# A change to a kernel

A Trainium2 kernel in Tile for eight cores. Each change is traced through the code before it is run; then its result is given, and at the end why.

## The inputs

From the reference program:

~~~python
D_MODEL = 1024
BATCH = 1
SEQ = 2048
DEPTH = 1
D_MIX = 2 * D_MODEL
M_WIDTH = D_MIX // 2
M_HEADS = 4
M_HD = M_WIDTH // M_HEADS
M_CHUNK = 64
CONV_K = 4
A_WIDTH = D_MIX - M_WIDTH
A_HEADS = 8
A_VHD = A_WIDTH // A_HEADS
A_QKD = A_VHD // 2
Q_BLOCK = 128
N_BUCKETS = 32
MAX_DIST = 128
EPS = 1e-6
SPLIT_SIZES = (M_WIDTH, M_WIDTH, M_WIDTH, M_WIDTH, M_WIDTH, M_HEADS, M_HEADS,
               A_WIDTH, A_WIDTH, A_WIDTH, A_WIDTH)
D_IN = 5 * M_WIDTH + 2 * M_HEADS + 4 * A_WIDTH
kernel_name = "hymba_mlstm_diffattn_hybrid"
_drawn_inputs = setup_float32
def setup_float32(seed: int = 0) -> dict:
    key = jax.random.key(0)
    ks = jax.random.split(key, 20)
    f32 = jnp.float32
    nrm = lambda k, s: jax.random.normal(k, s, f32)
    return {
        "x": nrm(ks[0], (BATCH, SEQ, D_MODEL)),
        "c": nrm(ks[1], (BATCH, D_MODEL)),
        "norm_w": 1.0 + 0.02 * nrm(ks[2], (DEPTH, D_MODEL)),
        "w_ada": 0.3 * D_MODEL ** -0.5 * nrm(ks[3], (DEPTH, D_MODEL, 3 * D_MODEL)),
        "b_ada": 0.01 * nrm(ks[4], (DEPTH, 3 * D_MODEL)),
        "w_in": D_MODEL ** -0.5 * nrm(ks[5], (DEPTH, D_MODEL, D_IN)),
        "b_i": 0.1 * nrm(ks[6], (DEPTH, M_HEADS)),
        "b_f": jnp.linspace(3.0, 6.0, M_HEADS, dtype=f32)[None, :] + 0.1 * nrm(ks[7], (DEPTH, M_HEADS)),
        "conv_q_w": CONV_K ** -0.5 * nrm(ks[8], (DEPTH, CONV_K, M_WIDTH)),
        "conv_k_w": CONV_K ** -0.5 * nrm(ks[9], (DEPTH, CONV_K, M_WIDTH)),
        "m_norm_w": 1.0 + 0.02 * nrm(ks[10], (DEPTH, M_WIDTH)),
        "lambda_q1": 0.1 * nrm(ks[11], (DEPTH, A_QKD)),
        "lambda_k1": 0.1 * nrm(ks[12], (DEPTH, A_QKD)),
        "lambda_q2": 0.1 * nrm(ks[13], (DEPTH, A_QKD)),
        "lambda_k2": 0.1 * nrm(ks[14], (DEPTH, A_QKD)),
        "a_norm_w": 1.0 + 0.02 * nrm(ks[15], (DEPTH, A_VHD)),
        "rel_bias": 0.5 * nrm(ks[16], (N_BUCKETS, A_HEADS)),
        "w_out": D_MIX ** -0.5 * nrm(ks[17], (DEPTH, D_MIX, D_MODEL)),
        "final_norm_w": 1.0 + 0.02 * nrm(ks[18], (D_MODEL,)),
    }
def setup_float32(seed=0):
    import zlib
    import numpy as np
    out = dict(_drawn_inputs(seed))
    spreads = {}
    factors = {'norm_w': 8.0,
     'b_ada': 8.0,
     'b_i': 200.0,
     'b_f': 2.739,
     'conv_q_w': 4.28,
     'conv_k_w': 4.174,
     'm_norm_w': 150.683,
     'lambda_q1': 6.966,
     'lambda_k1': 8.0,
     'lambda_q2': 8.0,
     'lambda_k2': 8.0,
     'a_norm_w': 120.134,
     'rel_bias': 5.043,
     'final_norm_w': 25.344}
    for name, (base, spread) in spreads.items():
        noise = np.random.default_rng([zlib.crc32(name.encode()), seed]).standard_normal(out[name].shape)
        drawn = base * np.exp(spread * noise) if base else spread * noise
        out[name] = __import__('jax').numpy.asarray(drawn.astype(out[name].dtype))
    for name, factor in factors.items():
        out[name] = (out[name] * factor).astype(out[name].dtype)
    return out
def setup_inputs():
    return {k: jnp.asarray(v).astype(jnp.bfloat16) for k, v in setup_float32(0).items()}
~~~

## The kernel

This version passes the check below.

~~~python
import numpy as np
import ml_dtypes
import concourse.bass as bass
from concourse import mybir
from concourse.kernels.custom_comms.mesh import tile_mesh_allgather_device, tile_mesh_alltoall_device
F32 = mybir.dt.float32
BF = mybir.dt.bfloat16
FH = mybir.dt.float16
AF = mybir.ActivationFunctionType
ALU = mybir.AluOpType
AX = mybir.AxisListType
G8 = [list(range(8))]
LN64 = float(np.log(64.0))
def input_shard_spec():
    c8 = ("core_a", "core_b", "hbm")
    h4 = ("core_a", "core_b")
    return {
        "w_ada": (None, None, c8),
        "b_ada": (None, c8),
        "b_i": (None, h4),
        "b_f": (None, h4),
        "conv_q_w": (None, None, h4),
        "conv_k_w": (None, None, h4),
        "rel_bias": (None, c8),
    }
def _consts():
    ident = np.eye(128, dtype=np.float32)
    tri = np.triu(np.ones((128, 128), np.float32))
    anti = np.ascontiguousarray(ident[::-1])
    mask = np.where(tri > 0, 0.0, -1e30).astype(np.float32)
    n = np.arange(383) - 127
    nn = np.maximum(n, 1).astype(np.float32)
    large = 16 + (np.log(nn / 16.0) / np.log(8.0) * 16).astype(np.int32)
    bucket = np.where(n < 16, np.maximum(n, 0), np.minimum(large, 31))
    oh = np.zeros((33, 383), np.float32)
    for i in range(383):
        if n[i] < 0:
            oh[32, i] = -60000.0
        else:
            oh[bucket[i], i] += 1.0
            oh[31, i] -= 1.0
    pm = np.zeros((8, 128, 8), np.float32)
    for p in range(8):
        for r in range(8):
            if r // 2 == p // 2:
                pm[p, :, r] = 0.5
    return ident, tri, anti, mask, np.ascontiguousarray(oh[:, ::-1]), pm
def kernel(tc, ins, outs):
    nc = tc.nc
    out = outs[0]
    ident_n, tri_n, anti_n, mask_n, oh_n, pm_n = _consts()
    c_f32 = nc.inline_tensor(np.concatenate([ident_n, tri_n], 1), name="c_f32")
    c_bf = nc.inline_tensor(np.concatenate([ident_n, mask_n], 1).astype(ml_dtypes.bfloat16), name="c_bf")
    c_fh = nc.inline_tensor(np.concatenate([ident_n, anti_n], 1).astype(np.float16), name="c_fh")
    c_oh = nc.inline_tensor(oh_n, name="c_oh")
    c_pm = nc.inline_tensor(pm_n, name="c_pm")
    val_d = nc.dram_tensor("val_d", [383], FH, kind="Internal")
    x = ins["x"][0]
    w_in = ins["w_in"][0].rearrange("(k p) n -> p k n", p=128)
    pid = nc.sync.partition_id()
    hid = pid // 2
    from contextlib import ExitStack
    with ExitStack() as es:
        OV = es.enter_context(tc.tile_pool(name="over", bufs=1))
        P = es.enter_context(tc.tile_pool(name="keep", bufs=1))
        R = es.enter_context(tc.tile_pool(name="rot", bufs=2))
        PS = es.enter_context(tc.tile_pool(name="ps", bufs=2, space=bass.MemoryType.PSUM))
        K = 1024
        RB = 56 * K
        RC = 88 * K
        def ov(shape, dt, name, off):
            return OV.tile(shape, dt, name=name, offset=off)
        def sbk():
            return PS.tile([128, 512], F32, name="sbk", tag="sbk", bufs=4)
        def mid():
            return PS.tile([128, 512], F32, name="mid", tag="mid")
        def sm():
            return PS.tile([128, 512], F32, name="sm", tag="sm")
        rows = P.tile([16, 128], BF, name="rows")
        nc.sync.dma_start(out=rows[0:8, :], in_=ins["c"][0].rearrange("(k p) -> k p", p=128))
        nc.sync.dma_start(out=rows[8:16, :], in_=ins["norm_w"][0].rearrange("(k p) -> k p", p=128))
        cf = P.tile([128, 256], F32, name="cf")
        nc.scalar.dma_start(out=cf[:], in_=c_f32[:, :])
        identf, tri = cf[:, 0:128], cf[:, 128:256]
        xo = ov([128, 2, 1024], BF, "xo", RC)
        nc.sync.dma_start(out=xo[:], in_=x[bass.ds(pid * 256, 256), :].rearrange("(a p) d -> p a d", p=128))
        wada = ov([128, 8, 384], BF, "wada", RC + 4 * K)
        nc.sync.dma_start(out=wada[:], in_=ins["w_ada"][0].rearrange("(k p) n -> p k n", p=128))
        bada = P.tile([3, 128], BF, name="bada")
        nc.scalar.dma_start(out=bada[:], in_=ins["b_ada"][0].rearrange("(j p) -> j p", p=128))
        cb = P.tile([128, 256], BF, name="cb")
        nc.scalar.dma_start(out=cb[:], in_=c_bf[:, :])
        identb, maskb = cb[:, 0:128], cb[:, 128:256]
        ch = P.tile([128, 256], FH, name="ch")
        nc.scalar.dma_start(out=ch[:], in_=c_fh[:, :])
        identh, antih = ch[:, 0:128], ch[:, 128:256]
        xt = [ov([128, 4, 1024], BF, f"xt{q}", RB + 8 * K * q) for q in range(4)]
        for q in range(4):
            nc.sync.dma_start(out=xt[q][:], in_=x[512 * q : 512 * q + 512, :].rearrange("(a p) d -> p a d", p=128))
        w = ov([128, 8, 1410], BF, "w", 32 * K)
        A0 = 5128
        for dst, src, n in (
            (0, hid * 256, 256), (256, hid * 256 + 1024, 256),
            (512, pid * 128 + A0, 128), (640, pid * 128 + (A0 + 1024), 128),
            (768, pid * 128 + 2048, 128), (896, pid * 128 + 3072, 128), (1024, pid * 128 + 4096, 128),
            (1152, pid * 128 + (A0 + 2048), 128), (1280, pid * 128 + (A0 + 3072), 128),
            (1408, hid + 5120, 1), (1409, hid + 5124, 1),
        ):
            nc.sync.dma_start(out=w[:, :, dst : dst + n], in_=w_in[:, :, bass.ds(src, n)])
        cw = P.tile([4, 512], BF, name="cw")
        nc.scalar.dma_start(out=cw[:, 0:256], in_=ins["conv_q_w"][0])
        nc.scalar.dma_start(out=cw[:, 256:512], in_=ins["conv_k_w"][0])
        lamr = P.tile([1, 4, 64], BF, name="lamr")
        for i, k in enumerate(("lambda_q1", "lambda_q2", "lambda_k1", "lambda_k2")):
            nc.scalar.dma_start(out=lamr[:, i, :], in_=ins[k][:, :])
        oh = ov([33, 383], F32, "oh", 54 * K + 256)
        nc.scalar.dma_start(out=oh[:], in_=c_oh[:, :])
        rbb = P.tile([32, 1], BF, name="rbb")
        nc.scalar.dma_start(out=rbb[:], in_=ins["rel_bias"][:, :])
        nwr = P.tile([9, 128], BF, name="nwr")
        nc.scalar.dma_start(out=nwr[0:8, :], in_=ins["m_norm_w"][0].rearrange("(k p) -> k p", p=128))
        nc.scalar.dma_start(out=nwr[8:9, :], in_=ins["a_norm_w"][:, :])
        gbr = P.tile([1, 2], BF, name="gbr")
        nc.scalar.dma_start(out=gbr[:, 0:1], in_=ins["b_i"][:, :])
        nc.scalar.dma_start(out=gbr[:, 1:2], in_=ins["b_f"][:, :])
        pmt = P.tile([128, 8], F32, name="pmt")
        nc.sync.dma_start(out=pmt[:], in_=c_pm[bass.ds(pid, 1), :, :].rearrange("a p r -> p (a r)"))
        neghalf = P.tile([128, 64], F32, name="neghalf")
        nc.gpsimd.memset(neghalf[:], -0.5)
        onesr = P.tile([1, 128], F32, name="onesr")
        nc.gpsimd.memset(onesr[:], 1.0)
        ones2 = P.tile([128, 128], F32, name="ones2")
        nc.gpsimd.memset(ones2[:], 1.0)
        thc = P.tile([8, 128], F32, name="thc")
        nc.scalar.activation(out=thc[:], in_=rows[0:8, :], func=AF.Tanh, scale=0.5)
        sc8 = P.tile([16, 128], F32, name="sc8")
        nc.vector.tensor_copy(out=sc8[:], in_=rows[:])
        nc.vector.scalar_tensor_tensor(out=sc8[0:8, :], in0=thc[:], scalar=1.0, in1=rows[0:8, :], op0=ALU.add, op1=ALU.mult)
        pt = sm()
        nc.tensor.transpose(pt[:, 0:16], sc8[:], identf[0:16, 0:16])
        cT = P.tile([128, 8], FH, name="cT")
        nc.scalar.activation(out=cT[:], in_=pt[:, 0:8], func=AF.Copy, scale=0.5)
        nwT = P.tile([128, 8], F32, name="nwT")
        nc.scalar.copy(out=nwT[:], in_=pt[:, 8:16])
        badf = P.tile([3, 128], F32, name="badf")
        nc.vector.tensor_copy(out=badf[:], in_=bada[:])
        pm_ = sm()
        nc.tensor.transpose(pm_[:, 8:11], badf[:], identf[0:3, 0:3])
        bcol = P.tile([128, 3], F32, name="bcol")
        nc.vector.tensor_copy(out=bcol[:], in_=pm_[:, 8:11])
        pm2 = sm()
        for j in range(3):
            for k in range(8):
                nc.tensor.matmul(pm2[:, j : j + 1], wada[:, k, j * 128 : j * 128 + 128], cT[:, k : k + 1], start=(k == 0), stop=(k == 7))
        own = P.tile([128, 5], F32, name="own")
        nc.vector.tensor_tensor(out=own[:, 0:3], in0=pm2[:, 0:3], in1=bcol[:], op=ALU.add)
        ss = P.tile([128, 2], F32, name="ss")
        sqj = ov([128, 1024], BF, "sqj", RC + 10 * K)
        for a in range(2):
            nc.scalar.activation(out=sqj[:], in_=xo[:, a, :], func=AF.Square, accum_out=ss[:, a : a + 1])
        nc.gpsimd.tensor_scalar(out=ss[:], in0=ss[:], scalar1=1.0 / 1024, scalar2=1e-6, op0=ALU.mult, op1=ALU.add)
        nc.gpsimd.tensor_tensor(out=own[:, 3:5], in0=ss[:], in1=neghalf[:, 0:2], op=ALU.pow)
        pr = sm()
        nc.tensor.transpose(pr[0:5, 0:128], own[:], identf)
        agin = P.tile([5, 128], F32, name="agin")
        nc.vector.tensor_copy(out=agin[:], in_=pr[0:5, 0:128])
        agout = ov([5, 8, 128], F32, "agout", RC + 12 * K)
        tile_mesh_allgather_device(tc, agout[:], agin[:], "R p f -> S p R f", replica_groups=G8)
        pg = sm()
        for r in range(8):
            nc.tensor.transpose(pg[:, 5 * r : 5 * r + 5], agout[:, r, :], identf[0:5, 0:5])
        pgv = pg[:, 0:40].rearrange("p (r c) -> p r c", c=5)
        md = P.tile([128, 40], F32, name="md")
        nc.vector.tensor_copy(out=md[:, 0:16].rearrange("p (r c) -> p r c", c=2), in_=pgv[:, :, 3:5])
        nc.vector.tensor_copy(out=md[:, 16:40].rearrange("p (r c) -> p r c", c=3), in_=pgv[:, :, 0:3])
        shiftT = md[:, 16:24]
        gT = P.tile([128, 8], F32, name="gT")
        nc.vector.scalar_tensor_tensor(out=gT[:], in0=md[:, 24:32], scalar=1.0, in1=nwT[:], op0=ALU.add, op1=ALU.mult)
        es.enter_context(tc.manual_schedule(engines={mybir.EngineType.PE}))
        hT = ov([128, 8, 2048], FH, "hT", 0)
        for cch in range(4):
            dg = R.tile([128, 4, 128], FH, name="dgx")
            for t in range(4):
                nc.gpsimd.tensor_scalar(out=dg[:, t, :], in0=identh, scalar1=md[:, 4 * cch + t : 4 * cch + t + 1], scalar2=None, op0=ALU.mult)
            for k in range(8):
                ph = mid()
                for t in range(4):
                    nc.tensor.matmul(ph[:, t * 128 : t * 128 + 128], xt[cch][:, t, k * 128 : k * 128 + 128], dg[:, t, :], start=True, stop=True)
                dst = hT[:, k, cch * 512 : cch * 512 + 512]
                if k % 2:
                    nc.vector.tensor_scalar(out=dst, in0=ph[:], scalar1=gT[:, k : k + 1], scalar2=shiftT[:, k : k + 1], op0=ALU.mult, op1=ALU.add)
                else:
                    nc.scalar.activation(out=dst, in_=ph[:], func=AF.Identity, scale=gT[:, k : k + 1], bias=shiftT[:, k : k + 1])
        pcw = sm()
        pcb = PS.tile([128, 1024], BF, name="pcb", tag="sm")
        for j in range(4):
            nc.tensor.transpose(pcb[:, 4 * j : 4 * j + 4], cw[:, 128 * j : 128 * j + 128], identb[0:4, 0:4])
        nwf = P.tile([9, 128], F32, name="nwf")
        nc.vector.tensor_copy(out=nwf[:], in_=nwr[:])
        nc.tensor.transpose(pcw[:, 16:25], nwf[:], identf[0:9, 0:9])
        lp = P.tile([1, 2, 64], F32, name="lp")
        nc.vector.tensor_tensor(out=lp[:], in0=lamr[:, 0:2, :], in1=lamr[:, 2:4, :], op=ALU.mult)
        ls = P.tile([1, 8], F32, name="ls")
        nc.vector.tensor_reduce(out=ls[:, 0:2], in_=lp[:], axis=AX.X, op=ALU.add)
        nc.scalar.activation(out=ls[:, 2:4], in_=ls[:, 0:2], func=AF.Exp)
        nc.vector.tensor_tensor(out=ls[:, 4:5], in0=ls[:, 3:4], in1=ls[:, 2:3], op=ALU.subtract)
        nc.vector.tensor_scalar(out=ls[:, 4:5], in0=ls[:, 4:5], scalar1=0.2, scalar2=None, op0=ALU.subtract)
        nc.vector.tensor_copy(out=ls[:, 5:7], in_=gbr[:])
        nc.tensor.matmul(pcw[:, 25:28], onesr[:], ls[:, 4:7], start=True, stop=True)
        sconst = P.tile([128, 28], F32, name="sconst")
        nc.vector.tensor_copy(out=sconst[:, 0:16], in_=pcb[:, 0:16])
        nc.vector.tensor_copy(out=sconst[:, 16:28], in_=pcw[:, 16:28])
        lamv = P.tile([128, 2], F32, name="lamv")
        nc.vector.memset(lamv[:], 1.0)
        nc.vector.tensor_copy(out=lamv[:, 1:2], in_=sconst[:, 25:26])
        rbx = P.tile([33, 1], F32, name="rbx")
        nc.vector.memset(rbx[:], 1.0)
        nc.vector.tensor_copy(out=rbx[0:32, :], in_=rbb[:])
        pv = sm()
        nc.tensor.matmul(pv[0:1, 0:383], rbx[:], oh[:], start=True, stop=True)
        vrow = P.tile([1, 383], FH, name="vrow")
        nc.vector.tensor_copy(out=vrow[:], in_=pv[0:1, 0:383])
        nc.scalar.dma_start(out=val_d[:].unsqueeze(0), in_=vrow[:])
        bt = P.tile([128, 256], FH, name="bt")
        nc.scalar.dma_start(out=bt[:], in_=bass.AP(val_d, 0, [[1, 128], [1, 256]]))
        wsc = P.tile([128, 9], F32, name="wsc")
        nc.vector.tensor_scalar(out=wsc[:, 0:8], in0=sconst[:, 16:24], scalar1=0.25, scalar2=None, op0=ALU.mult)
        nc.vector.tensor_scalar(out=wsc[:, 8:9], in0=sconst[:, 24:25], scalar1=0.4, scalar2=None, op0=ALU.mult)
        wo = ov([128, 16, 1024], BF, "wo", RB)
        nc.sync.dma_start(out=wo[:], in_=ins["w_out"][0].rearrange("(k p) n -> p k n", p=128))
        qks, vms = {}, {}
        halo = P.tile([128, 4, 4], BF, name="halo")
        nc.gpsimd.memset(halo[:], 0.0)
        aq = P.tile([128, 2048], FH, name="aq")
        kz = [P.tile([128, 2048], FH, name=f"kz{m}") for m in range(2)]
        nc.gpsimd.memset(kz[0][64:128, :], 0.0)
        nc.gpsimd.memset(kz[1][0:64, :], 0.0)
        va = P.tile([128, 16, 128], FH, name="va")
        gm = P.tile([128, 16, 128], BF, name="gm")
        ga = P.tile([128, 16, 128], BF, name="ga")
        gat = P.tile([128, 16, 2], F32, name="gat")
        dgc = P.tile([128, 16, 128], BF, name="dgc")
        for i in range(16):
            nc.vector.tensor_scalar(out=dgc[:, i, :], in0=identb, scalar1=sconst[:, i : i + 1], scalar2=None, op0=ALU.mult)
        def pgate(tp):
            t0 = tp * 2
            pz = sm()
            for t in range(2):
                tt = t0 + t
                for k in range(8):
                    nc.tensor.matmul(pz[:, t * 130 : t * 130 + 130], hT[:, k, tt * 128 : tt * 128 + 128], w[:, k, 1280:1410], start=(k == 0), stop=(k == 7))
            pzv = pz[:, 0:260].rearrange("p (t f) -> p t f", t=2)
            ta = R.tile([128, 2, 128], BF, name="ta")
            nc.scalar.activation(out=ta[:], in_=pzv[:, :, 0:128], func=AF.Tanh, scale=0.5)
            nc.vector.scalar_tensor_tensor(out=ga[:, t0 : t0 + 2, :], in0=ta[:], scalar=1.0, in1=pzv[:, :, 0:128], op0=ALU.add, op1=ALU.mult)
            nc.vector.tensor_copy(out=gat[:, t0 : t0 + 2, :], in_=pzv[:, :, 128:130])
        def proj(cch):
            tk = slice(cch * 512, cch * 512 + 512)
            qk = OV.tile([128, 4, 512], BF, name="qk", offset=RC, bufs=2)
            vm = R.tile([128, 4, 129], BF, name="vm")
            nc.gpsimd.memset(vm[:, :, 128:129], 1.0)
            qks[cch], vms[cch] = qk, vm
            raws = {}
            def conv(j):
                y = mid()
                for tp in range(4):
                    nc.tensor.matmul(y[:], dgc[:, 4 * j + tp, :], raws[j][:, 1 + tp : 513 + tp], start=(tp == 0), stop=(tp == 3))
                th = R.tile([128, 512], BF, name="cth", bufs=2)
                nc.scalar.activation(out=th[:], in_=y[:], func=AF.Tanh, scale=0.5)
                nc.vector.scalar_tensor_tensor(out=qk[:, j, :], in0=th[:], scalar=1.0, in1=y[:], op0=ALU.add, op1=ALU.mult)
            def group(col):
                ph = mid()
                for k in range(8):
                    nc.tensor.matmul(ph[:], w[:, k, col : col + 128], hT[:, k, tk], start=(k == 0), stop=(k == 7))
                    if k % 2 and k < 7:
                        yield 1024
                return ph
            ph = yield from group(512)
            nc.scalar.activation(out=aq[:, tk], in_=ph[:], func=AF.Copy, scale=0.125)
            yield 1024
            ph = yield from group(640)
            nc.scalar.copy(out=kz[0][0:64, tk], in_=ph[0:64, :])
            nc.vector.tensor_copy(out=kz[1][64:128, tk], in_=ph[64:128, :])
            yield 1024
            for j in range(4):
                ph = yield from group(j * 128)
                raw = R.tile([128, 516], BF, name="raw", bufs=2)
                nc.gpsimd.tensor_copy(out=raw[:, 0:4], in_=halo[:, j, :])
                nc.scalar.copy(out=raw[:, 4:516], in_=ph[:])
                nc.gpsimd.tensor_copy(out=halo[:, j, :], in_=raw[:, 512:516])
                raws[j] = raw
                yield 1024
                if j:
                    conv(j - 1)
                    yield 2048
            for t in range(4):
                tt = cch * 4 + t
                pb = mid()
                for k in range(8):
                    nc.tensor.matmul(pb[:], hT[:, k, tt * 128 : tt * 128 + 128], w[:, k, 768:1280], start=(k == 0), stop=(k == 7))
                    if k % 2 and k < 7:
                        yield 1024
                nc.scalar.copy(out=vm[:, t, 0:128], in_=pb[:, 0:128])
                nc.vector.tensor_copy(out=va[:, tt, :], in_=pb[:, 384:512])
                tz = R.tile([128, 256], BF, name="tz")
                nc.scalar.activation(out=tz[:], in_=pb[:, 128:384], func=AF.Tanh, scale=0.5)
                u = R.tile([128, 128], BF, name="u")
                nc.vector.scalar_tensor_tensor(out=u[:], in0=tz[:, 128:256], scalar=1.0, in1=pb[:, 256:384], op0=ALU.add, op1=ALU.mult)
                nc.vector.scalar_tensor_tensor(out=gm[:, tt, :], in0=tz[:, 0:128], scalar=1.0, in1=u[:], op0=ALU.add, op1=ALU.mult)
                yield 1024
                if t == 0:
                    conv(3)
                    yield 2048
        stage = [P.tile([128, 8, 256], BF, name=f"stage{i}") for i in range(2)]
        def segs_of(qb):
            ke = (qb + 1) * 128
            return [(s0, min(s0 + 512, ke)) for s0 in range(0, ke, 512)]
        def s_unit(qb, st, si, m):
            s0, s1 = segs_of(qb)[si]
            n = s1 - s0
            w0 = max(qb - 1, 0) * 128
            qs = slice(qb * 128, qb * 128 + 128)
            ps = sbk()
            lo = max(s0, w0)
            near = lo < s1
            nc.tensor.matmul(ps[:, 0:n], aq[:, qs], kz[m][:, s0:s1], start=True, stop=not near)
            if near:
                bo = lo - (qb - 1) * 128
                nc.tensor.matmul(ps[:, lo - s0 : n], antih, bt[:, bo : bo + s1 - lo], start=False, stop=True)
            nc.vector.tensor_reduce(out=st["nm"][:, m, si : si + 1], in_=ps[:, 0:n], axis=AX.X, op=ALU.max, negate=True)
            pp = R.tile([128, 512], FH, name="pp", bufs=16)
            nc.scalar.activation(out=pp[:, 0:n], in_=ps[:, 0:n], func=AF.Exp, bias=st["nm"][:, m, si : si + 1], accum_out=st["l"][:, m, si : si + 1])
            st["p"][m, si] = pp
            return n + (s1 - lo if near else 0)
        def s_start(qb):
            return {
                "nm": R.tile([128, 2, 4], F32, name="nm", bufs=3),
                "l": R.tile([128, 2, 4], F32, name="l", bufs=3),
                "p": {},
            }
        def s_end(qb, st):
            ns = len(segs_of(qb))
            nm, l = st["nm"], st["l"]
            cf_ = R.tile([128, 2, 4], F32, name="cf_", bufs=3)
            if ns == 1:
                nc.vector.reciprocal(out=cf_[:, :, 0], in_=l[:, :, 0])
                nc.vector.tensor_tensor(out=cf_[:, :, 0], in0=cf_[:, :, 0], in1=lamv[:], op=ALU.mult)
            else:
                mm = R.tile([128, 2], F32, name="mm")
                nc.vector.tensor_reduce(out=mm[:], in_=nm[:, :, 0:ns], axis=AX.X, op=ALU.min)
                ee = R.tile([128, 2, 4], F32, name="ee")
                nc.vector.tensor_tensor(out=ee[:, :, 0:ns], in0=mm[:].unsqueeze(2).to_broadcast([128, 2, ns]), in1=nm[:, :, 0:ns], op=ALU.subtract)
                nc.scalar.activation(out=ee[:, :, 0:ns], in_=ee[:, :, 0:ns], func=AF.Exp)
                nc.vector.tensor_tensor(out=l[:, :, 0:ns], in0=l[:, :, 0:ns], in1=ee[:, :, 0:ns], op=ALU.mult)
                lt = R.tile([128, 2], F32, name="lt")
                nc.vector.tensor_reduce(out=lt[:], in_=l[:, :, 0:ns], axis=AX.X, op=ALU.add)
                nc.vector.reciprocal(out=lt[:], in_=lt[:])
                nc.vector.tensor_tensor(out=lt[:], in0=lt[:], in1=lamv[:], op=ALU.mult)
                nc.vector.tensor_tensor(out=cf_[:, :, 0:ns], in0=ee[:, :, 0:ns], in1=lt[:].unsqueeze(2).to_broadcast([128, 2, ns]), op=ALU.mult)
            dg = R.tile([128, 2, 4, 128], FH, name="dga")
            for m in range(2):
                for si in range(ns):
                    nc.vector.tensor_scalar(out=dg[:, m, si, :], in0=identh, scalar1=cf_[:, m, si : si + 1], scalar2=None, op0=ALU.mult)
            st["dg"] = dg
            st["po"] = None
        def w_unit(qb, st, g):
            s0, s1 = segs_of(qb)[g]
            n = s1 - s0
            pw = mid()
            for i in range(n // 128):
                for m in range(2):
                    nc.tensor.matmul(pw[:, i * 128 : i * 128 + 128], st["p"][m, g][:, i * 128 : i * 128 + 128], st["dg"][:, m, g, :], start=(m == 0), stop=(m == 1))
            wt = R.tile([128, 512], FH, name="wt", bufs=3)
            nc.scalar.copy(out=wt[:, 0:n], in_=pw[:, 0:n])
            st["wt", g] = wt
            return 2 * n
        def av_unit(qb, st, g):
            s0, s1 = segs_of(qb)[g]
            if g == 0:
                st["po"] = sm()
            po = st["po"]
            for i in range((s1 - s0) // 128):
                kb = g * 4 + i
                nc.tensor.matmul(po[:, 0:128], st["wt", g][:, i * 128 : i * 128 + 128], va[:, kb, :], start=(kb == 0), stop=(kb == qb))
            if s1 == (qb + 1) * 128:
                sq = R.tile([128, 128], BF, name="sqa")
                s2 = R.tile([128, 2], F32, name="s2")
                nc.scalar.activation(out=sq[:], in_=po[:, 0:128], func=AF.Square, accum_out=s2[:, 0:1])
                nc.gpsimd.tensor_scalar(out=s2[:, 0:1], in0=s2[:, 0:1], scalar1=1.0 / 128, scalar2=1e-6, op0=ALU.mult, op1=ALU.add)
                nc.gpsimd.tensor_tensor(out=s2[:, 1:2], in0=s2[:, 0:1], in1=neghalf[:, 0:1], op=ALU.pow)
                nc.vector.scalar_tensor_tensor(out=stage[qb // 8][:, qb % 8, 128:256], in0=po[:, 0:128], scalar=s2[:, 1:2], in1=ga[:, qb, :], op0=ALU.mult, op1=ALU.mult)
            return s1 - s0
        def attn_tail(qb, st):
            ns = len(segs_of(qb))
            for i in range(ns + 1):
                if i:
                    c = av_unit(qb, st, i - 1)
                    if i == ns:
                        return c
                    yield c
                c = w_unit(qb, st, i)
                yield c
        def attn_all():
            prev = None
            for qb in range(16):
                st = s_start(qb)
                tail = attn_tail(*prev) if prev else iter(())
                for si in range(len(segs_of(qb))):
                    for m in range(2):
                        yield s_unit(qb, st, si, m)
                        c = next(tail, None)
                        if c:
                            yield c
                s_end(qb, st)
                yield from tail
                prev = (qb, st)
                if qb % 4 == 3:
                    yield -1
            yield from attn_tail(*prev)
            yield -1
        gg = {}
        def gates():
            li = P.tile([128, 16], F32, name="li")
            nc.vector.tensor_scalar(out=li[:], in0=gat[:, :, 0], scalar1=sconst[:, 26:27], scalar2=None, op0=ALU.add)
            f = P.tile([128, 16], F32, name="f")
            nc.vector.tensor_scalar(out=f[:], in0=gat[:, :, 1], scalar1=sconst[:, 27:28], scalar2=None, op0=ALU.add)
            e = P.tile([128, 16], F32, name="e")
            nc.vector.scalar_tensor_tensor(out=e[:], in0=f[:], scalar=-1.0, in1=f[:], op0=ALU.mult, op1=ALU.max)
            nc.scalar.activation(out=e[:], in_=e[:], func=AF.Exp, scale=-1.0)
            nc.scalar.activation(out=e[:], in_=e[:], func=AF.Ln, bias=1.0)
            lf = P.tile([128, 16], F32, name="lf")
            nc.vector.scalar_tensor_tensor(out=lf[:], in0=f[:], scalar=0.0, in1=e[:], op0=ALU.min, op1=ALU.subtract)
            pc = sm()
            nc.tensor.matmul(pc[:, 0:16], tri, lf[:], start=True, stop=True)
            nc.tensor.matmul(pc[:, 16:32], ones2[:], lf[:], start=True, stop=True)
            tot = P.tile([128, 16], F32, name="tot")
            nc.vector.tensor_copy(out=tot[:], in_=pc[:, 16:32])
            inc = P.tile([128, 17], F32, name="inc")
            nc.vector.memset(inc[:, 0:1], 0.0)
            nc.vector.tensor_tensor_scan(out=inc[:, 1:17], data0=ones2[:, 0:16], data1=tot[:], initial=0.0, op0=ALU.mult, op1=ALU.add)
            B = P.tile([128, 16], F32, name="B")
            nc.vector.tensor_tensor(out=B[:], in0=pc[:, 0:16], in1=inc[:, 0:16], op=ALU.add)
            a = P.tile([128, 16], F32, name="a")
            nc.vector.tensor_tensor(out=a[:], in0=li[:], in1=B[:], op=ALU.subtract)
            pa = sm()
            nc.tensor.transpose(pa[0:16, 0:128], a[:], identf)
            aT = P.tile([16, 128], F32, name="aT")
            nc.vector.tensor_copy(out=aT[:], in_=pa[0:16, 0:128])
            cm = P.tile([16, 128], F32, name="cm")
            nc.vector.tensor_tensor_scan(out=cm[:], data0=aT[:], data1=aT[:], initial=-3e38, op0=ALU.max, op1=ALU.max)
            pb_ = sm()
            nc.tensor.transpose(pb_[0:1, 0:16], cm[:, 127:128], identf[0:16, 0:16])
            cr = P.tile([1, 16], F32, name="cr")
            nc.vector.tensor_copy(out=cr[:], in_=pb_[0:1, 0:16])
            mr = P.tile([1, 17], F32, name="mr")
            nc.vector.memset(mr[:, 0:1], 0.0)
            nc.vector.tensor_tensor_scan(out=mr[:, 1:17], data0=cr[:], data1=cr[:], initial=0.0, op0=ALU.max, op1=ALU.max)
            pd = sm()
            nc.tensor.transpose(pd[0:16, 0:1], mr[:, 0:16], identf[0:1, 0:1])
            mpc = P.tile([16, 1], F32, name="mpc")
            nc.vector.tensor_copy(out=mpc[:], in_=pd[0:16, 0:1])
            Mt = P.tile([128, 128], BF, name="Mt")
            nc.gpsimd.memset(Mt[:], 0.0)
            nc.vector.tensor_scalar(out=Mt[0:16, :], in0=cm[:], scalar1=mpc[:], scalar2=None, op0=ALU.max)
            Mtf = P.tile([16, 128], F32, name="Mtf")
            nc.vector.tensor_copy(out=Mtf[:], in_=Mt[0:16, :])
            mrb = P.tile([1, 17], BF, name="mrb")
            nc.vector.tensor_copy(out=mrb[:], in_=mr[:])
            mrf = P.tile([1, 17], F32, name="mrf")
            nc.vector.tensor_copy(out=mrf[:], in_=mrb[:])
            pe_ = sm()
            nc.tensor.transpose(pe_[:, 0:16], Mtf[:], identf[0:16, 0:16])
            nc.tensor.matmul(pe_[:, 16:33], onesr[:], mrf[:], start=True, stop=True)
            Mc = P.tile([128, 33], F32, name="Mc")
            nc.vector.tensor_copy(out=Mc[:], in_=pe_[:, 0:33])
            M, Mp, Me = Mc[:, 0:16], Mc[:, 16:32], Mc[:, 17:33]
            ex = P.tile([128, 4, 16], F32, name="ex")
            nc.vector.tensor_tensor(out=ex[:, 0, :], in0=Mp, in1=M, op=ALU.subtract)
            nc.vector.tensor_tensor(out=ex[:, 1, :], in0=Mp, in1=Me, op=ALU.subtract)
            nc.vector.scalar_tensor_tensor(out=ex[:, 2, :], in0=a[:], scalar=-LN64, in1=Me, op0=ALU.add, op1=ALU.subtract)
            nc.vector.scalar_tensor_tensor(out=ex[:, 3, :], in0=B[:], scalar=-1.0, in1=M, op0=ALU.mult, op1=ALU.subtract)
            nc.scalar.activation(out=ex[:], in_=ex[:], func=AF.Exp)
            ab = P.tile([128, 16], F32, name="ab")
            nc.vector.tensor_scalar(out=ab[:], in0=a[:], scalar1=-LN64, scalar2=None, op0=ALU.add)
            nidb = P.tile([128, 16], BF, name="nidb")
            nc.vector.tensor_scalar(out=nidb[:], in0=identb[:, 0:16], scalar1=-1.0, scalar2=None, op0=ALU.mult)
            gg.update(wq=ex[:, 0, :], dec=ex[:, 1, :], ws=ex[:, 2, :], em=ex[:, 3, :], ab=ab, Mt=Mt, nidb=nidb)
        C = P.tile([128, 258], F32, name="C")
        nc.gpsimd.memset(C[:], 0.0)
        num = ov([128, 16, 129], F32, "num", RC + 8 * K)
        bs = P.tile([128, 16, 6], F32, name="bs")
        cbf = [None]
        def m_head(c):
            tk = slice(c % 4 * 128, c % 4 * 128 + 128)
            qk = [qks[c // 4][:, j, :] for j in range(4)]
            pd = sm()
            nc.tensor.matmul(pd[:, 0:128], gg["nidb"][:, c : c + 1].to_broadcast([128, 128]), gg["Mt"][:], start=True, stop=False)
            nc.tensor.matmul(pd[:, 0:128], identb, maskb, start=False, stop=True)
            for d in range(2):
                nc.tensor.matmul(pd[:, 128:256], qk[2 + d][:, tk], qk[d][:, tk], start=(d == 0), stop=(d == 1))
            pk = pd[:, 256:384].bitcast(BF)
            if c < 15:
                for d in range(2):
                    nc.tensor.transpose(pk[:, d * 128 : d * 128 + 128], qk[2 + d][:, tk], identb)
            D = R.tile([128, 128], BF, name="D")
            nc.scalar.activation(out=D[:], in_=pd[:, 0:128], func=AF.Exp, bias=gg["ab"][:, c : c + 1])
            W = R.tile([128, 128], BF, name="W")
            nc.vector.tensor_tensor(out=W[:], in0=pd[:, 128:256], in1=D[:], op=ALU.mult)
            kw = None
            if c < 15:
                kw = R.tile([128, 256], BF, name="kw")
                nc.scalar.activation(out=kw[:], in_=pk, func=AF.Copy, scale=gg["ws"][:, c : c + 1])
            return W, kw
        def m_body(c, W, kw):
            tk = slice(c % 4 * 128, c % 4 * 128 + 128)
            qk = [qks[c // 4][:, j, :] for j in range(4)]
            vm = vms[c // 4][:, c % 4, :]
            pn = sm()
            if c:
                for d in range(2):
                    nc.tensor.matmul(pn[:, 129:258], qk[d][:, tk], cbf[0][:, d * 129 : d * 129 + 129], start=(d == 0), stop=(d == 1))
            nc.tensor.matmul(pn[:, 0:129], W[:], vm, start=True, stop=True)
            if c:
                tmp = R.tile([128, 129], F32, name="tmp")
                nc.scalar.activation(out=tmp[:], in_=pn[:, 129:258], func=AF.Copy, scale=gg["wq"][:, c : c + 1])
                nc.vector.tensor_tensor(out=num[:, c, :], in0=pn[:, 0:129], in1=tmp[:], op=ALU.add)
            else:
                nc.vector.tensor_copy(out=num[:, c, :], in_=pn[:, 0:129])
            nc.vector.bn_stats(out=bs[:, c, :], in_=num[:, c, 0:128])
        def m_state(c, kw):
            vm = vms[c // 4][:, c % 4, :]
            pC = sm()
            for d in range(2):
                nc.tensor.matmul(pC[:, d * 129 : d * 129 + 129], kw[:, d * 128 : d * 128 + 128], vm, start=True, stop=True)
            nc.vector.scalar_tensor_tensor(out=C[:], in0=C[:], scalar=gg["dec"][:, c : c + 1], in1=pC[:, 0:258], op0=ALU.mult, op1=ALU.add)
            cn = R.tile([128, 258], BF, name="cn")
            nc.gpsimd.tensor_copy(out=cn[:], in_=C[:])
            return cn
        def mlstm4(cch):
            heads = {}
            for c in range(4 * cch, 4 * cch + 5):
                if c < 4 * cch + 4:
                    heads[c] = m_head(c)
                    yield 768
                p = c - 1
                if p >= 4 * cch:
                    W, kw = heads.pop(p)
                    cn = m_state(p, kw) if p < 15 else None
                    yield 258
                    m_body(p, W, kw)
                    cbf[0] = cn
                    yield 387
            if cch % 2:
                mfinish(cch // 2)
        def mfinish(pc):
            c0 = pc * 8
            b6 = bs[:, c0 : c0 + 8, :]
            st = P.tile([128, 8, 2], F32, name=f"st{pc}")
            t1 = R.tile([128, 8], F32, name="t1")
            t2 = R.tile([128, 8], F32, name="t2")
            nc.vector.tensor_tensor(out=t1[:], in0=b6[:, :, 1], in1=b6[:, :, 4], op=ALU.add)
            nc.vector.tensor_scalar(out=st[:, :, 0], in0=t1[:], scalar1=0.5, scalar2=None, op0=ALU.mult)
            nc.vector.tensor_tensor(out=t2[:], in0=b6[:, :, 1], in1=b6[:, :, 1], op=ALU.mult)
            nc.vector.tensor_tensor(out=t1[:], in0=b6[:, :, 4], in1=b6[:, :, 4], op=ALU.mult)
            nc.vector.tensor_tensor(out=t2[:], in0=t2[:], in1=t1[:], op=ALU.add)
            nc.vector.tensor_tensor(out=t1[:], in0=b6[:, :, 2], in1=b6[:, :, 5], op=ALU.add)
            nc.vector.scalar_tensor_tensor(out=t2[:], in0=t2[:], scalar=64.0, in1=t1[:], op0=ALU.mult, op1=ALU.add)
            nc.vector.tensor_scalar(out=st[:, :, 1], in0=t2[:], scalar1=1.0 / 128, scalar2=None, op0=ALU.mult)
            ev = P.tile([128, 8, 16], F32, name=f"ev{pc}")
            tile_mesh_allgather_device(tc, ev[:], st[:].rearrange("p a b -> p (a b)"), "R p f -> S p R f", replica_groups=G8)
            sel = P.tile([128, 8, 2], F32, name=f"sel{pc}")
            selv = sel[:].rearrange("p a b -> p (a b)")
            nc.vector.tensor_scalar(out=selv, in0=ev[:, 0, :], scalar1=pmt[:, 0:1], scalar2=None, op0=ALU.mult)
            for r in range(1, 8):
                nc.vector.scalar_tensor_tensor(out=selv, in0=ev[:, r, :], scalar=pmt[:, r : r + 1], in1=selv, op0=ALU.mult, op1=ALU.add)
            rr = P.tile([128, 8], F32, name=f"rr{pc}")
            nc.vector.scalar_tensor_tensor(out=rr[:], in0=num[:, c0 : c0 + 8, 128], scalar=-1.0, in1=num[:, c0 : c0 + 8, 128], op0=ALU.mult, op1=ALU.max)
            nc.vector.tensor_tensor(out=rr[:], in0=rr[:], in1=gg["em"][:, c0 : c0 + 8], op=ALU.max)
            nc.vector.reciprocal(out=rr[:], in_=rr[:])
            v = R.tile([128, 8], F32, name="v")
            nc.vector.tensor_tensor(out=v[:], in0=sel[:, :, 0], in1=sel[:, :, 0], op=ALU.mult)
            nc.vector.tensor_tensor(out=v[:], in0=sel[:, :, 1], in1=v[:], op=ALU.subtract)
            nc.vector.tensor_scalar(out=v[:], in0=v[:], scalar1=0.0, scalar2=None, op0=ALU.max)
            nc.vector.tensor_tensor(out=v[:], in0=v[:], in1=rr[:], op=ALU.mult)
            nc.vector.tensor_tensor(out=v[:], in0=v[:], in1=rr[:], op=ALU.mult)
            nc.vector.tensor_scalar(out=v[:], in0=v[:], scalar1=1e-6, scalar2=None, op0=ALU.add)
            nc.gpsimd.tensor_tensor(out=v[:], in0=v[:], in1=neghalf[:, 0:8], op=ALU.pow)
            nc.vector.tensor_tensor(out=rr[:], in0=rr[:], in1=v[:], op=ALU.mult)
            for i in range(8):
                c = c0 + i
                hn = R.tile([128, 128], BF, name="hn")
                nc.vector.tensor_scalar(out=hn[:], in0=num[:, c, 0:128], scalar1=sel[:, i, 0:1], scalar2=rr[:, i : i + 1], op0=ALU.subtract, op1=ALU.mult)
                nc.gpsimd.tensor_tensor(out=stage[pc][:, i, 0:128], in0=hn[:], in1=gm[:, c, :], op=ALU.mult)
        acts = {}
        def a2a(pc):
            act = ov([128, 8, 256], BF, f"act{pc}", 32 * K)
            tile_mesh_alltoall_device(tc, act[:], stage[pc][:], replica_groups=G8)
            acts[pc] = act
        def outp(pc):
            act = acts[pc]
            aT_ = ov([128, 16, 128], BF, f"aT{pc}", 36 * K)
            for g in range(4):
                pk = PS.tile([128, 1024], BF, name="pk2", tag="mid")
                for j in range(4):
                    kt = g * 4 + j
                    nc.tensor.transpose(pk[:, j * 128 : j * 128 + 128], act[:, kt % 8, (kt // 8) * 128 : (kt // 8) * 128 + 128], identb)
                if g < 2:
                    for j in range(4):
                        kt = g * 4 + j
                        nc.vector.tensor_scalar(out=aT_[:, kt, :], in0=pk[:, j * 128 : j * 128 + 128], scalar1=wsc[:, kt : kt + 1], scalar2=None, op0=ALU.mult)
                else:
                    nc.scalar.activation(out=aT_[:, g * 4 : g * 4 + 4, :], in_=pk[:, 0:512], func=AF.Copy, scale=wsc[:, 8:9])
                yield 512
            z = ov([128, 1024], F32, f"z{pc}", 40 * K)
            for hf in range(2):
                py = mid()
                hs = slice(hf * 512, hf * 512 + 512)
                for kt in range(16):
                    nc.tensor.matmul(py[:], aT_[:, kt, :], wo[:, kt, hs], start=(kt == 0), stop=(kt == 15))
                    if kt % 2:
                        yield 1024
                nc.vector.tensor_tensor(out=z[:, hs], in0=py[:], in1=gbc[:, hs], op=ALU.mult)
                nc.gpsimd.tensor_tensor(out=z[:, hs], in0=z[:, hs], in1=xres[:, pc, hs], op=ALU.add)
            zs = P.tile([128, 2], F32, name=f"zs{pc}")
            zj = ov([128, 1024], BF, f"zj{pc}", 46 * K)
            nc.scalar.activation(out=zj[:], in_=z[:], func=AF.Square, accum_out=zs[:, 0:1])
            nc.gpsimd.tensor_scalar(out=zs[:, 0:1], in0=zs[:, 0:1], scalar1=1.0 / 1024, scalar2=1e-6, op0=ALU.mult, op1=ALU.add)
            nc.gpsimd.tensor_tensor(out=zs[:, 1:2], in0=zs[:, 0:1], in1=neghalf[:, 0:1], op=ALU.pow)
            zo = ov([128, 1024], BF, f"zo{pc}", 44 * K)
            nc.vector.scalar_tensor_tensor(out=zo[:], in0=z[:], scalar=zs[:, 1:2], in1=fnw[:], op0=ALU.mult, op1=ALU.mult)
            ev = ov([128, 8, 1024], BF, f"evo{pc}", 16 * K * pc)
            tile_mesh_allgather_device(tc, ev[:], zo[:], "R p f -> S p R f", replica_groups=G8)
            nc.sync.dma_start(out=out[0, pc * 1024 : pc * 1024 + 1024, :].rearrange("(r p) d -> p r d", p=128), in_=ev[:])
        def run(streams):
            live = [[g, tot, 0] for g, tot in streams]
            while live:
                it = min(live, key=lambda v: v[2] / v[1])
                c = next(it[0], None)
                if c is None or c < 0:
                    live.remove(it)
                else:
                    it[2] += c
        for tp in range(8):
            pgate(tp)
        gates()
        run([(proj(0), 49000)])
        att = attn_all()
        atot = [sum(5 * 128 * (qb + 1) + 512 for qb in range(4 * i, 4 * i + 4)) for i in range(4)]
        for cch in range(4):
            st_ = [(att, atot[cch])]
            if cch < 3:
                st_.append((proj(cch + 1), 49000))
                st_.append((mlstm4(cch), 5700))
            else:
                a2a(0)
                xres = ov([128, 2, 1024], BF, "xres", 48 * K)
                for pc in range(2):
                    nc.sync.dma_start(out=xres[:, pc, :], in_=x[bass.ds(pid * 128 + 1024 * pc, 128), :])
                fnw = ov([128, 1024], BF, "fnw", 28 * K + 512)
                nc.sync.dma_start(out=fnw[:], in_=ins["final_norm_w"][:].partition_broadcast(128))
                gcol = md[:, 32:40]
                gbc = ov([128, 1024], F32, "gbc", 52 * K)
                for hf in range(2):
                    pgb = mid()
                    for j in range(4):
                        nc.tensor.matmul(pgb[:, j * 128 : j * 128 + 128], gcol[:, 4 * hf + j : 4 * hf + j + 1].to_broadcast([128, 128]), identf, start=True, stop=True)
                    nc.vector.tensor_copy(out=gbc[:, hf * 512 : hf * 512 + 512], in_=pgb[:])
                st_.append((mlstm4(3), 4000))
                st_.append((outp(0), 18500))
            run(st_)
        run([(att, 1)])
        a2a(1)
        run([(outp(1), 1)])
~~~

## The check

Each version is built for the chip and then run in the instruction-level simulator with its race detector on. The run must end, and the outputs must be finite and agree with the reference within bounds. A version can fail by a data race, a semaphore race, a deadlock, NaN or inf, wrong values, a read of memory that it has not written, or a refusal by the build. The simulator fills memory that was never written with NaN and refuses most reads of bytes that still belong to an earlier tile. Tile gives a tile its slot at its first write; tiles of one tag take their slots in the order in which the code first writes them, while other ready work may be reordered; a deadlock over slots is found when the kernel is built.

## Change 1, to the kernel above

~~~diff
--- before.py
+++ after.py
@@ -178,19 +178,26 @@
         nc.vector.scalar_tensor_tensor(out=gT[:], in0=md[:, 24:32], scalar=1.0, in1=nwT[:], op0=ALU.add, op1=ALU.mult)
         es.enter_context(tc.manual_schedule(engines={mybir.EngineType.PE}))
         hT = ov([128, 8, 2048], FH, "hT", 0)
+        dgx = []
         for cch in range(4):
-            dg = R.tile([128, 4, 128], FH, name="dgx")
+            dg = R.tile([128, 4, 128], FH, name="dgx", bufs=4)
+            dgx.append(dg)
             for t in range(4):
-                nc.gpsimd.tensor_scalar(out=dg[:, t, :], in0=identh, scalar1=md[:, 4 * cch + t : 4 * cch + t + 1], scalar2=None, op0=ALU.mult)
-            for k in range(8):
-                ph = mid()
-                for t in range(4):
-                    nc.tensor.matmul(ph[:, t * 128 : t * 128 + 128], xt[cch][:, t, k * 128 : k * 128 + 128], dg[:, t, :], start=True, stop=True)
-                dst = hT[:, k, cch * 512 : cch * 512 + 512]
-                if k % 2:
-                    nc.vector.tensor_scalar(out=dst, in0=ph[:], scalar1=gT[:, k : k + 1], scalar2=shiftT[:, k : k + 1], op0=ALU.mult, op1=ALU.add)
-                else:
-                    nc.scalar.activation(out=dst, in_=ph[:], func=AF.Identity, scale=gT[:, k : k + 1], bias=shiftT[:, k : k + 1])
+                eng = nc.gpsimd if cch > 1 else nc.vector
+                eng.tensor_scalar(out=dg[:, t, :], in0=identh, scalar1=md[:, 4 * cch + t : 4 * cch + t + 1], scalar2=None, op0=ALU.mult)
+        def hgen(a, b):
+            for cch in range(a, b):
+                dg = dgx[cch]
+                for k in range(8):
+                    ph = mid()
+                    for t in range(4):
+                        nc.tensor.matmul(ph[:, t * 128 : t * 128 + 128], xt[cch][:, t, k * 128 : k * 128 + 128], dg[:, t, :], start=True, stop=True)
+                    dst = hT[:, k, cch * 512 : cch * 512 + 512]
+                    if k % 2:
+                        nc.vector.tensor_scalar(out=dst, in0=ph[:], scalar1=gT[:, k : k + 1], scalar2=shiftT[:, k : k + 1], op0=ALU.mult, op1=ALU.add)
+                    else:
+                        nc.scalar.activation(out=dst, in_=ph[:], func=AF.Identity, scale=gT[:, k : k + 1], bias=shiftT[:, k : k + 1])
+                    yield 512
         pcw = sm()
         pcb = PS.tile([128, 1024], BF, name="pcb", tag="sm")
         for j in range(4):
@@ -242,6 +249,12 @@
         dgc = P.tile([128, 16, 128], BF, name="dgc")
         for i in range(16):
             nc.vector.tensor_scalar(out=dgc[:, i, :], in0=identb, scalar1=sconst[:, i : i + 1], scalar2=None, op0=ALU.mult)
+        def pgates(a, b):
+            for tp in range(a, b):
+                yield from pgate(tp)
+        def pg_late():
+            yield from pgates(4, 8)
+            yield from gates()
         def pgate(tp):
             t0 = tp * 2
             pz = sm()
@@ -249,11 +262,14 @@
                 tt = t0 + t
                 for k in range(8):
                     nc.tensor.matmul(pz[:, t * 130 : t * 130 + 130], hT[:, k, tt * 128 : tt * 128 + 128], w[:, k, 1280:1410], start=(k == 0), stop=(k == 7))
+                if t == 0:
+                    yield 1040
             pzv = pz[:, 0:260].rearrange("p (t f) -> p t f", t=2)
             ta = R.tile([128, 2, 128], BF, name="ta")
             nc.scalar.activation(out=ta[:], in_=pzv[:, :, 0:128], func=AF.Tanh, scale=0.5)
             nc.vector.scalar_tensor_tensor(out=ga[:, t0 : t0 + 2, :], in0=ta[:], scalar=1.0, in1=pzv[:, :, 0:128], op0=ALU.add, op1=ALU.mult)
             nc.vector.tensor_copy(out=gat[:, t0 : t0 + 2, :], in_=pzv[:, :, 128:130])
+            yield 1040
         def proj(cch):
             tk = slice(cch * 512, cch * 512 + 512)
             qk = OV.tile([128, 4, 512], BF, name="qk", offset=RC, bufs=2)
@@ -405,12 +421,15 @@
             for qb in range(16):
                 st = s_start(qb)
                 tail = attn_tail(*prev) if prev else iter(())
+                i = 0
                 for si in range(len(segs_of(qb))):
                     for m in range(2):
                         yield s_unit(qb, st, si, m)
-                        c = next(tail, None)
-                        if c:
-                            yield c
+                        i += 1
+                        for _ in range(2 if i >= 3 else 0):
+                            c = next(tail, None)
+                            if c:
+                                yield c
                 s_end(qb, st)
                 yield from tail
                 prev = (qb, st)
@@ -430,6 +449,7 @@
             nc.scalar.activation(out=e[:], in_=e[:], func=AF.Ln, bias=1.0)
             lf = P.tile([128, 16], F32, name="lf")
             nc.vector.scalar_tensor_tensor(out=lf[:], in0=f[:], scalar=0.0, in1=e[:], op0=ALU.min, op1=ALU.subtract)
+            yield 3000
             pc = sm()
             nc.tensor.matmul(pc[:, 0:16], tri, lf[:], start=True, stop=True)
             nc.tensor.matmul(pc[:, 16:32], ones2[:], lf[:], start=True, stop=True)
@@ -442,12 +462,14 @@
             nc.vector.tensor_tensor(out=B[:], in0=pc[:, 0:16], in1=inc[:, 0:16], op=ALU.add)
             a = P.tile([128, 16], F32, name="a")
             nc.vector.tensor_tensor(out=a[:], in0=li[:], in1=B[:], op=ALU.subtract)
+            yield 3000
             pa = sm()
             nc.tensor.transpose(pa[0:16, 0:128], a[:], identf)
             aT = P.tile([16, 128], F32, name="aT")
             nc.vector.tensor_copy(out=aT[:], in_=pa[0:16, 0:128])
             cm = P.tile([16, 128], F32, name="cm")
             nc.vector.tensor_tensor_scan(out=cm[:], data0=aT[:], data1=aT[:], initial=-3e38, op0=ALU.max, op1=ALU.max)
+            yield 3000
             pb_ = sm()
             nc.tensor.transpose(pb_[0:1, 0:16], cm[:, 127:128], identf[0:16, 0:16])
             cr = P.tile([1, 16], F32, name="cr")
@@ -455,6 +477,7 @@
             mr = P.tile([1, 17], F32, name="mr")
             nc.vector.memset(mr[:, 0:1], 0.0)
             nc.vector.tensor_tensor_scan(out=mr[:, 1:17], data0=cr[:], data1=cr[:], initial=0.0, op0=ALU.max, op1=ALU.max)
+            yield 3000
             pd = sm()
             nc.tensor.transpose(pd[0:16, 0:1], mr[:, 0:16], identf[0:1, 0:1])
             mpc = P.tile([16, 1], F32, name="mpc")
@@ -468,6 +491,7 @@
             nc.vector.tensor_copy(out=mrb[:], in_=mr[:])
             mrf = P.tile([1, 17], F32, name="mrf")
             nc.vector.tensor_copy(out=mrf[:], in_=mrb[:])
+            yield 3000
             pe_ = sm()
             nc.tensor.transpose(pe_[:, 0:16], Mtf[:], identf[0:16, 0:16])
             nc.tensor.matmul(pe_[:, 16:33], onesr[:], mrf[:], start=True, stop=True)
@@ -640,10 +664,9 @@
                     live.remove(it)
                 else:
                     it[2] += c
-        for tp in range(8):
-            pgate(tp)
-        gates()
-        run([(proj(0), 49000)])
+        run([(hgen(0, 2), 1)])
+        run([(hgen(2, 4), 8200), (pgates(0, 4), 8300)])
+        run([(pg_late(), 24000), (proj(0), 49000)])
         att = attn_all()
         atot = [sum(5 * 128 * (qb + 1) + 512 for qb in range(4 * i, 4 * i + 4)) for i in range(4)]
         for cch in range(4):
~~~

### Trace

1. Hunks.
   - Hunk 1: all four `dgx` tiles are built up front (`bufs=4`, chunks 0 and 1 on Vector, 2 and 3 on GpSimd). The `hT` matmuls move into generator `hgen`, tag `mid`.
   - Hunk 2: `pgates` and `pg_late` are new names.
   - Hunk 3: `pgate` becomes a generator with two yields, holding `pz` (tag `sm`) across the first.
   - Hunk 4: `attn_all` starts the previous block's tail at the third `s_unit`, two steps at a time. It touches `pp`, `dga`, `wt`, `mid`, `sm`.
   - Hunks 5 to 9: `gates` gets five yields.
   - Hunk 10: the run order becomes `hgen(0, 2)`, then `hgen(2, 4)` with `pgates(0, 4)`, then `pg_late` with `proj(0)`.

2. Diagonals. Each `dgx` tile is 4*128*2 = 1024 bytes per partition, so four slots add 2 KiB to the pool. `identh` is SBUF fp16 and the scalar is an fp32 [128,1] column, `md[:, 4*cch+t]`, over columns 0..15 for cch 0..3. Both Vector and GpSimd may read and write SBUF. Four tiles for four slots means no reuse and no slot wait. The offset pool ends near 104 KiB, the kept tiles come to about 52.5 KiB and the rotating ones to about 41 KiB, against about 208 KiB usable. That is not within 5 KiB, although buffers inside the collective helpers are not printed.

3. Moved reads of `xt`. The tiles sit at `RB + 8*K*q`, that is 56..88 KiB. `wo = ov([128, 16, 1024], BF, "wo", RB)` takes 16*1024*2 = 32 KiB at 56 KiB: exactly the same bytes. Its load, `nc.sync.dma_start(out=wo[:], ...)`, was after the last `xt` read in the code. Now it is before every one of them, because `hgen` first runs at the end. Does the load overwrite `xt`?

4. A tile gets its slot at its first write, and the bytes at 56 KiB are still owned by `xt0..xt3`. A release of `xt` depends on all its accessors, the `hgen` matmuls included, however late they are traced. So the first write of `wo` must wait for those matmuls. Can that wait close a cycle? The `hgen` matmuls need `xt` (loaded earlier on the sync queue), `dgx`, a `mid` bank and `hT`'s place at 0..32 KiB. None comes from `wo` or from a sync DMA traced after it; the next sync DMA printed in this function is for `xres`, at cch 3. On TensorE, whose order is the traced one, `wo` is first read in `outp(0)`, far behind `hgen(2, 4)`. Even a sync queue held entirely at `wo` lets `hgen` finish. The wait ends and no cycle forms. This rests on overlap at explicit offsets being settled by release, which the passing text exercises only with reads traced before the new owner's write.

5. TensorE order. `pcb`, `pcw` and `pv` now come before the `hT` matmuls. Their inputs are `cw`, `nwf`, `ls`, `rbx`, `oh`, `onesr`, `identb` and `identf`, all from DMA, Vector, ScalarE and GpSimd work without `hT`. `oh` starts at 55552 and `w` ends at 32768 + 22560 = 55328, so they do not overlap. `pv` takes a slot of `sm` freed by the `sconst` copies. Nothing there waits on later TensorE work.

6. `hT` ranges. `hgen(0, 2)` alone fills columns 0..1023. `pgates(0, 4)` reads tt = 0..7, columns 0..1023: written. `hgen(2, 4)` writes 1024..2047 beside it. `run` returns only when both lists are empty, so `pg_late` with tt = 8..15 and `proj(0)` with columns 0..511 find their data under `hT`. The yields sum to 16*512 = 8192 and 4*2*1040 = 8320, which affect pacing only.

7. `pz` across a yield. Its group t = 0 ends with `stop=(k == 7)` before the yield. Group t = 1 starts with `start`, clearing the bank's bits but not its data, as the Trainium skill's PSUM page states, so columns 0..129 survive. Does another `sm` user run while `pz` is held? `hgen` and `proj` use only `mid`. `gates` follows `pgates` in the same generator. One bank of the two stays free.

8. `mid` in the new runs. `hgen` is the sole user in its runs and `proj` in the third. Each `hgen` tile has its four matmuls and its evacuation traced before the yield, so nothing is held.

9. `gates` as a generator. Each yield falls between a finished Vector result (`lf`, `a`, `cm`, `mr`, `mrf`) and the next `sm` tile. `pc` is read by `tot` and `B` before the second yield. All carried values are `P` tiles. Is the code after the last yield executed? `run` calls `next(it[0], None)` until it gives None, so `gg.update(...)` runs before the loop that traces `mlstm4(0)`. `pgates` names `pgate` before its definition, but it is resolved at call time. No bare call of `pgate` or `gates` is left.

10. Attention schedule. For qb = 0..3, ns = 1 and `i` reaches only 2, so the tail runs wholly in `yield from tail` after `s_end`. For qb = 8, ns = 3: units 1 and 2 alone, then two tail steps after each of units 3..6. The tail of qb 7 has w0, av0, w1, av1, four steps, and is empty after unit 4. For qb = 15, ns = 4: units 3..8 offer twelve steps for the eight of qb 14.

11. Can `pp` run out? The worst case is qb 14 and 15 together: 8 + 8 = 16 slots with `bufs=16`. Tile n waits on n − 16, which lies in qb − 2 or earlier, and that tail is exhausted before the iteration of qb starts. `dga` has two slots: block qb needs that of qb − 2, whose last `w_unit` is already traced. `nm`, `l` and `cf_` have three. `wt` holds at most two at a time.

12. Held banks. `proj` keeps `ph` over three yields and `outp` keeps `py` over eight, while `w_unit` uses `mid`. Each `pw` is finished and copied out without needing `ph`, so the free slot of the two is reused from the pool. `po` holds one `sm` bank until its last block while `mlstm4` uses the other; each of its tiles is drained by work that does not need `po`. Only one `po` is open, since a tail ends before the next begins.

13. Stage order. `a2a(0)` is traced at cch 3. By then the attention has passed qb = 11, with the tail of 10 exhausted, so `stage[0]` (qb 0..7) is complete, and `mfinish(0)` ran in cch 1. The last tail is drained by `run([(att, 1)])` before `a2a(1)`.

14. Weighing. Arithmetic is unchanged: the same operands in the same accumulation groups, with a different order. The riskiest new access is the `xt[cch][:, t, ...]` read in `hgen`, traced after the `wo` load over the same bytes. It closes with `xt` keeping its bytes until its last accessor and `hgen` needing nothing from `wo`. If that ownership rule did not cover explicit offsets, the failure would likely be a data race or a refused read. The forecast is a pass.

Verdict before the run: it passes the check (chance of passing: 74 in 100).

### Result

The version passed the check.

## Why change 1 passed

A near version read memory that it had not written, or went out of bounds:

~~~text
concourse.bass_interp.WorkerFailure: Worker process crashed during simulation: 1 (exit code 1), 2 (exit code 1), 3 (exit code 1), 4 (exit code 1), 5 (exit code 1), 6 (exit code 1), 7 (exit code 1), 8 (exit code 1)
Worker 1 raised RuntimeError: Attempt to read data for sbuf tensor gat_317 (id: 63) accessed memory that's partially uninitialized
(The other workers' errors are in this exception's `raised`, and on stderr.)
~~~

From that version to this one:

~~~diff
--- before.py
+++ after.py
@@ -253,7 +253,6 @@
             for tp in range(a, b):
                 yield from pgate(tp)
-        def gates_late():
-            for _ in range(16):
-                yield 1000
+        def pg_late():
+            yield from pgates(4, 8)
             yield from gates()
         def pgate(tp):
@@ -451,5 +450,5 @@
             lf = P.tile([128, 16], F32, name="lf")
             nc.vector.scalar_tensor_tensor(out=lf[:], in0=f[:], scalar=0.0, in1=e[:], op0=ALU.min, op1=ALU.subtract)
-            yield 512
+            yield 3000
             pc = sm()
             nc.tensor.matmul(pc[:, 0:16], tri, lf[:], start=True, stop=True)
@@ -464,5 +463,5 @@
             a = P.tile([128, 16], F32, name="a")
             nc.vector.tensor_tensor(out=a[:], in0=li[:], in1=B[:], op=ALU.subtract)
-            yield 512
+            yield 3000
             pa = sm()
             nc.tensor.transpose(pa[0:16, 0:128], a[:], identf)
@@ -471,5 +470,5 @@
             cm = P.tile([16, 128], F32, name="cm")
             nc.vector.tensor_tensor_scan(out=cm[:], data0=aT[:], data1=aT[:], initial=-3e38, op0=ALU.max, op1=ALU.max)
-            yield 512
+            yield 3000
             pb_ = sm()
             nc.tensor.transpose(pb_[0:1, 0:16], cm[:, 127:128], identf[0:16, 0:16])
@@ -479,5 +478,5 @@
             nc.vector.memset(mr[:, 0:1], 0.0)
             nc.vector.tensor_tensor_scan(out=mr[:, 1:17], data0=cr[:], data1=cr[:], initial=0.0, op0=ALU.max, op1=ALU.max)
-            yield 512
+            yield 3000
             pd = sm()
             nc.tensor.transpose(pd[0:16, 0:1], mr[:, 0:16], identf[0:1, 0:1])
@@ -493,5 +492,5 @@
             mrf = P.tile([1, 17], F32, name="mrf")
             nc.vector.tensor_copy(out=mrf[:], in_=mrb[:])
-            yield 512
+            yield 3000
             pe_ = sm()
             nc.tensor.transpose(pe_[:, 0:16], Mtf[:], identf[0:16, 0:16])
@@ -668,5 +667,5 @@
         run([(hgen(0, 2), 1)])
         run([(hgen(2, 4), 8200), (pgates(0, 4), 8300)])
-        run([(pgates(4, 8), 5000), (proj(0), 49000), (gates_late(), 60000)])
+        run([(pg_late(), 24000), (proj(0), 49000)])
         att = attn_all()
         atot = [sum(5 * 128 * (qb + 1) + 512 for qb in range(4 * i, 4 * i + 4)) for i in range(4)]
~~~

The easiest place to break is the read of `gat`. The first instruction of `gates()`, `nc.vector.tensor_scalar(out=li[:], in0=gat[:, :, 0]`, reads all 16 columns, while each `pgate` writes only two.

In this version `pg_late` runs `yield from pgates(4, 8)` and only then `yield from gates()`. `pgates(0, 4)` belongs to an earlier `run`, which returns with every list empty. So all eight writers are traced first, whatever the weights, and Tile's dependency tracking orders the read after them.

The near version put `gates_late` beside `pgates(4, 8)` with weights 60000 and 5000. `run` picks the smallest share. After 16 yields of 1000, `gates_late` stands at 16000/60000, about 0.27. By then `pgates` has yielded at 0.208 and 0.416, so only `pgate(4)` is complete. Columns 10 to 15 of `gat` have no writer in the trace yet, and a later-traced write cannot feed an earlier-traced read. That fits the message, `gat_317` "partially uninitialized", which names the tensor but not the columns. The changed yields come after that read and only alter pacing.

The rule comes from the code and the message: the writers of the part of a tile that an instruction reads must be traced before that reader. The other exposed place, the `wo` load over `xt`, also held in this run.

On a chip. No chip run of this version is shown, and a pass in the simulator leaves that open.

The trace in hindsight. The forecast was right. Step 1 misnumbers the hunks: the diff has nine, not ten, with the five yields of `gates` in hunks 5 to 8 (hunk 6 holds two) and the run order in hunk 9; nothing later rests on that numbering. Step 7 came closest to the deciding order, with "`gates` follows `pgates` in the same generator", but used it only for the `sm` banks. Step 9 checked what `gates` carries over its yields and did not name its first read, `gat[:, :, 0]`, so the risk that the near version hit was closed only by implication. The counts recomputed in steps 3, 5, 6, 10 and 11 hold: 32 KiB for `wo`, 55328 against 55552, 8192 and 8320, and 8 + 8 = 16 `pp` slots. The result settles the doubt left open in steps 4 and 14: releases at explicit offsets did cover `xt` against `wo` in this build and simulation.

To carry over. When straight-line phases become generators interleaved by weights, check for each reader of a whole tile that all its writers come earlier in the same generator or in a finished run, since weights pace the streams but do not state the dependency.
